# A change to a kernel

A Trainium2 kernel in raw Bass. Each change is traced through the code before it is run; then its result is given, and at the end why.

## The inputs

From the reference program:

~~~python
D_MODEL = 1024
BATCH = 1
SEQ = 256
DEPTH = 1
NSA_HEADS = 8
NSA_KV_HEADS = 2
NSA_HEAD_DIM = 64
CMP_BLOCK = 32
CMP_STRIDE = 16
CMP_HIDDEN = 256
SEL_BLOCK = 64
SEL_TOPK = 8
WINDOW = 512
Q_BLOCK = 64
FORCE_BONUS = 1e4
GLA_HEADS = 4
GLA_KEY_DIM = 64
GLA_VAL_DIM = 128
GLA_CHUNK = 64
GLA_GATE_RANK = 16
GLA_TAU = 16.0
ROPE_THETA = 500000.0
ROPE_DIM = NSA_HEAD_DIM // 4
N_EXPERTS = 32
TOP_K = 4
D_FF = 1024
SWIGLU_LIMIT = 7.0
SWIGLU_ALPHA = 1.702
EXPERT_BLOCK = 256
EPS = 1e-6
NEG_INF = -1e30
NSA_WIDTH = NSA_HEADS * NSA_HEAD_DIM
NSA_KV_WIDTH = NSA_KV_HEADS * NSA_HEAD_DIM
GLA_KEY_WIDTH = GLA_HEADS * GLA_KEY_DIM
GLA_WIDTH = GLA_HEADS * GLA_VAL_DIM
IN_SIZES = (NSA_WIDTH, NSA_KV_WIDTH, NSA_KV_WIDTH, NSA_KV_WIDTH, NSA_KV_WIDTH, NSA_KV_WIDTH, NSA_KV_WIDTH,
            NSA_HEADS * 3, GLA_KEY_WIDTH, GLA_KEY_WIDTH, GLA_WIDTH, GLA_GATE_RANK, GLA_WIDTH)
IN_WIDTH = sum(IN_SIZES)
kernel_name = 'hybrid_nsa_gla_moe_block'
~~~

The reference program's inputs, by name, type and shape:

~~~text
x: float32 [1, 256, 1024]
positions: int32 [1, 256]
norm1_g: float32 [1, 1024]
w_in: float32 [1, 1024, 2856]
nsa_q_norm_g: float32 [1, 64]
nsa_k_norm_g: float32 [1, 3, 64]
cmp_pos_k: float32 [1, 32, 64]
cmp_w1_k: float32 [1, 2048, 256]
cmp_w2_k: float32 [1, 256, 64]
cmp_pos_v: float32 [1, 32, 64]
cmp_w1_v: float32 [1, 2048, 256]
cmp_w2_v: float32 [1, 256, 64]
gla_w_gate: float32 [1, 16, 256]
gla_b_gate: float32 [1, 256]
gla_norm_g: float32 [1, 128]
w_out: float32 [1, 1024, 1024]
norm2_g: float32 [1, 1024]
w_router: float32 [1, 1024, 32]
b_router: float32 [1, 32]
w_gate_up: float32 [1, 32, 1024, 2048]
b_gate_up: float32 [1, 32, 2048]
w_down: float32 [1, 32, 1024, 1024]
b_down: float32 [1, 32, 1024]
~~~

## The kernel

This version passes the check below. Parts that the changes do not touch are left out, as marked.

~~~python
import math
import numpy as np
import concourse.bass as bass
from concourse import mybir
from contextlib import ExitStack
F32 = mybir.dt.float32
I32 = mybir.dt.int32
ALU = mybir.AluOpType
ACT = mybir.ActivationFunctionType
AX = mybir.AxisListType
P = 128
S, D = 256, 1024
NT = S // P
DK = D // P
DH = 64
HKV, G = 2, 4
HQ = HKV * G
NCMP, CST, CBL = 15, 16, 32
HID = 256
HKO = 32
NCW = HKO + NCMP
GH, DV, CH = 4, 128, 64
RANK = 16
GTAU = 16.0
E, TOPK, FF = 32, 4, 1024
CAP = 64
ROUNDS = S // CAP
EPS = 1e-6
NEG = -1e30
SCALE = DH ** -0.5
THETA, RD = 500000.0, 16
LIMIT, ALPHA = 7.0, 1.702
PROJ = [("w", 1024, 280), ("kv", 512, 512), ("q", 0, 512), ("gqk", 1304, 512), ("gv", 1816, 512), ("gr", 2344, 512)]
GLR_AT = 2328
NP = len(PROJ)
NF = NP + 4
NSLOT = 6
NRING = 10
PAIRS = ((0, 1), (4, 5), (6, 7), (2, 3), (8, 9))
NPAIR = len(PAIRS)
NSTEP = 5
FIRST, LAST = 3, 4
GROUPS = [-(-(E * (r + 1) - FIRST - LAST) // NSTEP) for r in range(ROUNDS)]
NPOS = NSTEP * GROUPS[-1] + FIRST + LAST + 1
SLOTW = 512 * DK
PIECES = 3
USES = NSTEP * PIECES // NPAIR
# ... lines 48 to 55 stand in the diff
QUARTERS = [(0, 0), (1, 0), (0, 1), (1, 1)]
N_SMALL = 10
N_LATE = 7
N_CONST = 20
FILLER = -3e38
MAGIC = 12582912.0
TWO_PI = (6.28125, 0.0019340515136718750, 2 * math.pi - 6.28125 - 0.0019340515136718750)
PI32 = 3.1415925
RSQRT_SEED = 1597463007.0
def heads_of(u):
    return HQ if UNITS[u][1] == 0 else HQ // 2
def exps_to(u):
    return sum(heads_of(n) for n in range(u + 1))
def decoder_layer(nc, x, positions, norm1_g, w_in, nsa_q_norm_g, nsa_k_norm_g, cmp_pos_k, cmp_w1_k, cmp_w2_k,
                  cmp_pos_v, cmp_w1_v, cmp_w2_v, gla_w_gate, gla_b_gate, gla_norm_g, w_out, norm2_g,
                  w_router, b_router, w_gate_up, b_gate_up, w_down, b_down, out):
    ctx = ExitStack()
    with ctx:
        place = [(nc.sbuf_base + 31) // 32 * 32]
        def at(name, shape, dt, offset):
            return nc.alloc_sbuf_tensor_at(name, shape, dt, offset=offset)
        def sb(name, shape, dt=F32):
            words = int(np.prod(shape[1:]))
            t = at(name, shape, dt, place[0])
            place[0] += (words * 4 + 31) // 32 * 32
            return t
        stage_at = place[0]
        stage = [sb(f"stage{i}", [P, SLOTW]) for i in range(NSLOT)]
        ident = sb("ident", [P, P])
        ones = sb("ones", [P, P])
        iota_i = sb("iota_i", [P, CAP], I32)
        iota_f = sb("iota_f", [P, CAP])
        posm = sb("posm", [P, NT, NPOS])
        gates4 = sb("gates4", [P, NT, NPOS])
        bias_t = sb("bias_t", [P, 2 * FF // P, E])
        rounds_f = sb("rounds_f", [P, 4])
        rounds_i = sb("rounds_i", [P, 1], I32)
        gt2 = sb("gt2", [P, 2 * DK])
        rs_y = sb("rs_y", [P, NT])
        xr = sb("xr", [P, NT, D])
        bdn = sb("bdn", [P, 512])
        gtt = sb("gtt", [P, S])
        extra = sb("extra", [P, SLOTW])
        spare = [place[0] + 4 * SLOTW * i for i in range(NRING - NSLOT - 1)]
        stage += [at(f"stage{NSLOT + i}", [P, SLOTW], F32, o) for i, o in enumerate(spare)]
        spare_end = place[0] + 4 * SLOTW * len(spare)
        eb = sb("eb", [P, NT, 256])
        en = sb("en", [P, NT, 256])
        es = sb("es", [P, NT, 256])
        loga = sb("loga", [P, NT, 256])
        kst = sb("kst", [P, 2, S])
        hid = sb("hid", [P, HID])
        hidt = sb("hidt", [P, 2, CH + NCW])
        qrt = sb("qrt", [P, G, S])
        assert place[0] <= spare[1]
        place[0] = spare[1]
        xt = sb("xt", [P, DK, S])
        qt = sb("qt", [P, G, S])
        sta = sb("sta", [P, 2, 3, DV])
        assert place[0] <= spare[2]
        place[0] = spare[2]
        pb_at = place[0]
        pb = sb("pb", [P, 2, HKV, 512])
        pt = sb("pt", [P, HKV, 512])
        kv = sb("kv", [P, NT, 512])
        assert place[0] <= spare_end
        place[0] = spare_end
        a_at = place[0]
        qdt = sb("qdt", [P, 2, S])
        kdt = sb("kdt", [P, 2, S])
        ats = sb("ats", [P, 2, NT, 2, P])
        b_at = place[0]
        gv = sb("gv", [P, NT, 512])
        gr = sb("gr", [P, NT, 512])
        stage.append(at(f"stage{NRING - 1}", [P, SLOTW], F32, a_at))
        assert place[0] == a_at + 4 * SLOTW
        slot_at = [stage_at + 4 * SLOTW * i for i in range(NSLOT)] + spare + [a_at]
        assert all(slot_at[b] == slot_at[a] + 4 * SLOTW for a, b in PAIRS)
        pairs = [at(f"pair{q}", [P, 2 * SLOTW], F32, slot_at[a]) for q, (a, b) in enumerate(PAIRS)]
        wrt = sb("wrt", [P, DK, E])
# ... lines 136 to 146 left out
        actf = sb("actf", [P, 4, 2, CAP])
        ys = sb("ys", [P, 512])
        onehot = sb("onehot", [P, NT, CAP])
        pgr = sb("pgr", [P, NT, 2, CAP])
        pgw = sb("pgw", [P, NT, 2, CAP])
        pgt = sb("pgt", [P, S])
        assert place[0] <= nc.sbuf_usable_end
        place[0] = shared
        rr = sb("rr", [P, NT, 12, DH])
        g12 = sb("g12", [P, 12, DH])
        vecs = sb("vecs", [1, 4 * DH + DV + E])
        gt = sb("gt", [P, NT, 24 + RANK])
        grows = sb("grows", [DK, P])
        grows2 = sb("grows2", [UP_PIECES, UP_K * P])
        glag = sb("glag", [P, DV])
        wgate = sb("wgate", [RANK + 1, 256])
        glrt = sb("glrt", [RANK + 1, S])
        w2 = sb("w2", [P, 2, 2, DH])
        cmask = sb("cmask", [P, 256])
        mc01 = sb("mc01", [P, NT, NCMP])
        mcneg = sb("mcneg", [P, NT, NCMP])
        tri = sb("tri", [P, P])
        after = sb("after", [P, P])
        blk2 = sb("blk2", [P, 2])
        gk0 = sb("gk0", [NCW, DH])
        kcn = sb("kcn", [NCW, DH])
        kcq = sb("kcq", [NCW, DH])
        vcs = sb("vcs", [NCW, DH])
        poss = sb("poss", [P, NT], I32)
        invf = sb("invf", [P, RD // 2])
        rope = sb("rope", [P, 5, NT, RD // 2])
        rtmp = sb("rtmp", [P, 4, 12, RD // 2])
        posl = sb("posl", [16, 2, P])
        post = sb("post", [P, 2, 16])
        kct = sb("kct", [P, NCMP])
        dect = sb("dect", [P, 2, 4])
        assert place[0] <= nc.sbuf_usable_end, (place[0], nc.sbuf_usable_end)
        junk = at("junk", [P, D], F32, pb_at)
        brow = at("brow", [E, 2 * FF], F32, pb_at)
        sq = at("sq", [P, 12, DH], F32, pb_at)
        tb = at("tb", [P, 2, 16, NCW], F32, a_at)
        kx = at("kx", [P, 2, HKV, P], F32, a_at + 6016)
        pcs = at("pcs", [P, NT, G, DH], F32, pb_at)
        sgr = at("sgr", [P, NT, 512], F32, shared)
        ot = at("ot", [P, DK, S], F32, a_at)
        gsq = at("gsq", [P, 2, 512], F32, shared + 4096)
        x1t = at("x1t", [P, DK, S], F32, b_at)
        sqx = gsq
        go = at("go", [P, NT, 512], F32, b_at)
        yout = at("yout", [P, NT, D], F32, yout_at)
        qd, kd, kstate = eb, en, es
        banks = [ctx.enter_context(nc.psum_tensor(f"bank{i}", [P, 512], F32)) for i in range(8)]
        up_banks, down_bank, x_bank = banks[4:6], banks[6], banks[7]
        st_used = [0]
        def stc(*shape):
            n = int(np.prod(shape))
            v = st[:, st_used[0]:st_used[0] + n]
            st_used[0] += n
            if len(shape) == 2:
                v = v.rearrange("p (a b) -> p a b", b=shape[1])
            if len(shape) == 3:
                v = v.rearrange("p (a b c) -> p a b c", b=shape[1], c=shape[2])
            return v
        ms_x, rs_x, nw_x, rq_x = stc(NT), stc(NT), stc(NT), stc(NT)
        ms_r, rs_r, nw_r = stc(NT, 12), stc(NT, 12), stc(NT, 12)
        ms_k, rs_k, nw_k = stc(1), stc(1), stc(1)
        ms_g, rs_g, nw_g = stc(NT, GH), stc(NT, GH), stc(NT, GH)
        ms_y, sd_y, nw_y, half_y = stc(NT), stc(NT), stc(NT), stc(NT)
        ms2 = stc(NT, 2)
        gsig = stc(NT, 24)
        cmax, cden = stc(NT, HQ), stc(NT, HQ)
        smax, sden, scoef = stc(len(UNITS), HQ), stc(len(UNITS), HQ), stc(len(UNITS), HQ)
        lg, lgm = stc(NT, E + TOPK), stc(NT, E + TOPK)
        top, msk, gate, lgr = stc(NT, 8), stc(NT, E), stc(NT, E), stc(NT, E)
        gsum, ntop = stc(NT), stc(NT)
        s = {n: ctx.enter_context(nc.semaphore("s_" + n)) for n in (
            "xin0 xin1 w_low grows1 grows g1_full g1t xt_full xt ms_x rsx proj_full proj small const act dve rope sin "
            "late rows_full gains glrw glrt_full glrt bias decay_full absz loga bexp dec qd qdt_full qdt at_full ats "
            "u_full sta sgr grg o_full gsq glaout kx_full kx post_full post tb h_full sigh hid ht_full hidt "
            "kc_full kcn kct_full kct gsg rn qt_full qt qr_ready qr_full qrt "
# ... lines 227 to 233 stand in the diff
            return w.rearrange("(k p) n -> p k n", p=P)
        def front_slot(i):
            width = 280 + RANK if i == 0 else 512
            return stage[i % NSLOT][:, 0:DK * width].rearrange("p (k n) -> p k n", k=DK)
        def comp_slot(i):
            return stage[i % NSLOT][:, 0:16 * HID].rearrange("p (k n) -> p k n", k=16)
        def front_arrived(eng, i):
            eng.wait_ge(s[f"stage{i % NSLOT}"], 16 * (i // NSLOT + 1))
        def front_loads(i):
            return len(range(i, NF, NSLOT)) if i < NSLOT else 0
        def piece(n, j):
            return j if n == 0 else PIECES * n - 1 + j
        def landed(eng, c, g=None):
            n = 16 * (c // NPAIR + 1)
# ... lines 248 to 254 stand in the diff
            eng.wait_ge(s[f"used{c % NPAIR}"], n if g is None else g * USES + n)
        def up_rows(q):
            return pairs[q].rearrange("p (k n) -> p k n", k=UP_K)
        def down_rows_of(q):
            return pairs[q].rearrange("p (k n) -> p k n", k=DN_K)
        def bc(ap, n):
            return ap.unsqueeze(len(ap.shape)).to_broadcast(list(ap.shape) + [n])
        w_up_v = w_gate_up[0].rearrange("e (j p i) n -> p e j (i n)", p=P, i=UP_K)
        w_dn_v = w_down[0].rearrange("e (p i) n -> p e (i n)", i=DN_K)
        def features(ti, k):
            j, i = k // UP_K, k % UP_K
            return xr[:, ti, UP_K * P * j:UP_K * P * (j + 1)].rearrange("p (q i) -> p i q", i=UP_K)[:, i, :]
        def source(e, j):
            return w_up_v[:, e, j, :] if j < UP_PIECES else w_dn_v[:, e, :]
        def half_columns(rows, half):
            return rows.rearrange("p (k b n) -> p k b n", b=2, n=512)[:, :, :, S * half:S * (half + 1)]
        def front_used(eng, i):
            if i < NP:
                eng.wait_ge(s["proj_full"], NT * (i + 1))
            elif i < NP + 2:
                eng.wait_ge(s["h_full"], i - NP + 1)
            else:
                eng.wait_ge(s["wo_full"], i - NP + 1)
        block = ctx.enter_context(nc.Block())
        @block.sync
        def _(sp):
            for ti in range(NT):
                sp.dma_start(xr[:, ti, :], x[0, ti * P:(ti + 1) * P, :]).then_inc(s[f"xin{ti}"], 16)
            w_in_v = split_k(w_in[0])
            for i in range(NF):
                if i >= NSLOT:
                    front_used(sp, i - NSLOT)
                if i < NP:
                    name, c0, width = PROJ[i]
                    src, dst = w_in_v[:, :, c0:c0 + width], front_slot(i)[:, :, 0:width]
                elif i < NP + 2:
                    src = split_k((cmp_w1_k, cmp_w1_v)[i - NP][0])
                    dst = comp_slot(i)
                else:
                    m = i - NP - 2
                    src, dst = split_k(w_out[0])[:, :, 512 * m:512 * (m + 1)], front_slot(i)
                if i == 0:
                    sp.dma_start(dst[:, 0:4, :], src[:, 0:4, :]).then_inc(s["w_low"], 16)
# ... lines 298 to 304 stand in the diff
            front_used(sp, NP)
            rows_in_place(0, 0, 0, 0, 2, "stage0")
            front_used(sp, NP + 1)
            rows_in_place(0, 0, 0, 2, 4, "ring0")
            front_used(sp, 4)
            rows_in_place(1, 0, 1, 0, 2, "stage4")
            sp.wait_ge(s["u_full"], 1)
            rows_in_place(2, 1, 0, 0, 2, "stage6")
            front_used(sp, 5)
            rows_in_place(1, 0, 1, 2, 4, "ring1")
            sp.wait_ge(s["o_full"], 1)
            rows_in_place(2, 1, 0, 2, 4, "ring2")
            sp.wait_ge(s["oc_half"], 3)
            rows_in_place(4, 0, 2, 0, 2, "down0")
            sp.wait_ge(s["wo_low"], 1)
            rows_in_place(3, 1, 1, 0, 1, "stage2")
            sp.wait_ge(s["wo_low"], 2)
            rows_in_place(3, 1, 1, 2, 3, "stage3")
            front_used(sp, NP + 2)
            rows_in_place(3, 1, 1, 1, 2, "stage2")
# ... lines 325 to 331 stand in the diff
            sp.wait_ge(s["used0"], 1)
            rows_in_place(0, 2, 0, 3, 4, "ring0")
            sp.wait_ge(s["rows_used"], 4)
# ... lines 335 to 351 stand in the diff
            sp.wait_ge(s["used0"], 2)
            rows_in_place(0, 2, 2, 3, 4, "ring0")
            sp.wait_ge(s["rows_used"], 13)
# ... lines 355 to 363 stand in the diff
                sp.wait_ge(s[f"used{c % NPAIR}"], g * USES + c // NPAIR)
            def expert_of(c):
                return (c + 1) // PIECES - (1 if (c + 1) % PIECES == UP_PIECES else 0)
            def fetch(c, g, expert):
                free(c, g)
                sp.dma_start(pairs[c % NPAIR][:], source(expert, (c + 1) % PIECES)).then_inc(s[f"ring{c % NPAIR}"], 16)
            first = 2 * NPAIR + PIECES
            with sp.Fori(0, groups) as g:
                experts = {d: sp.snap((g * NSTEP + d) % E, min_val=0, max_val=E - 1)
                           for d in sorted({expert_of(c) for c in range(first, first + NSTEP * PIECES)})}
                for c in range(first, first + NSTEP * PIECES):
                    fetch(c, g, experts[expert_of(c)])
            last = piece(FIRST + LAST - 1, 0)
            experts = {d: sp.snap((groups * NSTEP + d) % E, min_val=0, max_val=E - 1)
                       for d in range(expert_of(first), FIRST + LAST)}
            for c in range(first, last):
                fetch(c, groups, experts[expert_of(c)])
            this = experts[FIRST + LAST - 1]
            for j in range(UP_PIECES):
                free(last + j, groups)
                q = (last + j) % NPAIR
                rows_in_place(q, this, j, 0, 2, f"part{j}")
                rows_in_place(q, this, j, 2, 4, f"ring{q}")
            free(last + 2, groups)
            q = (last + 2) % NPAIR
            rows_in_place(q, experts[FIRST + LAST - 2], 2, 0, 2, "part2")
            rows_in_place(q, experts[FIRST + LAST - 2], 2, 2, 4, f"ring{q}")
            free(last + 3, groups)
            q = (last + 3) % NPAIR
            rows_in_place(q, this, 2, 0, 2, "part3")
            for half in range(2):
                sp.dma_start(half_columns(pairs[q][:, SLOTW:], half), half_columns(source(this, 2)[:, SLOTW:], half))\
                    .then_inc(s[f"tail{half + 1}"], 16)
            for half in range(2):
                for ti in range(NT):
                    sp.wait_ge(s["yout"], half * NT + ti + 1)
                    sp.wait_ge(s["yout_act"], half * NT + ti + 1)
                    sp.dma_start(out[0, ti * P:(ti + 1) * P, :].rearrange("p (b n) -> p b n", b=2)[:, :, S * half:S * (half + 1)],
                                 yout[:, ti, :].rearrange("p (b n) -> p b n", b=2)[:, :, S * half:S * (half + 1)])\
                        .then_inc(s["out"], 16)
            sp.wait_ge(s["out"], 16 * 2 * NT)
        @block.gpsimd
        def _(pool):
            c = [0]
            def step(ins):
                c[0] += 1
                ins.then_inc(s["const"], 1)
                pool.wait_ge(s["const"], c[0])
            def select(t, compare_op, fill, base, pattern, mult):
                step(nc.gpsimd.affine_select(out=t, in_=t, compare_op=compare_op, fill=fill, base=base,
                                             pattern=pattern, channel_multiplier=mult))
            step(nc.gpsimd.memset(ident[:], 0.0))
            select(ident[:], ALU.not_equal, 1.0, 0, [[-1, P]], 1)
            pool.dma_start(grows2[:], norm2_g[0].rearrange("(j q) -> j q", j=UP_PIECES)).then_inc(s["grows"], 16)
            step(nc.gpsimd.memset(glrt[:], 1.0))
            step(nc.gpsimd.memset(ones[:], 1.0))
            small = [
                (wgate[0:RANK, :], gla_w_gate[0]),
                (wgate[RANK:RANK + 1, :], gla_b_gate[0:1, :]),
                (poss[:], positions[0].rearrange("(t p) -> p t", p=P)),
                (vecs[:, 0:DH], nsa_q_norm_g[0:1, :]),
                (vecs[:, DH:4 * DH], nsa_k_norm_g.rearrange("o b d -> o (b d)")),
                (vecs[:, 4 * DH:4 * DH + DV], gla_norm_g[0:1, :]),
                (vecs[:, 4 * DH + DV:], b_router[0:1, :]),
                (brow[:], b_gate_up[0]),
                (posl[:, 0, :], cmp_pos_k[0].rearrange("(c i) d -> c (i d)", i=2)),
                (posl[:, 1, :], cmp_pos_v[0].rearrange("(c i) d -> c (i d)", i=2)),
            ]
            late = [
                (w2[:, 0, :, :], split_k(cmp_w2_k[0])),
                (w2[:, 1, :, :], split_k(cmp_w2_v[0])),
                (wrt[:].rearrange("p (j i) e -> p j (i e)", i=UP_K), w_router[0].rearrange("(j p i) e -> p j (i e)", p=P, i=UP_K)),
            ] + [(bdn[r * E:(r + 1) * E, :], b_down[0][:, 512 * (r % 2):512 * (r % 2) + 512]) for r in range(4)]
            assert len(small) == N_SMALL and len(late) == N_LATE
            pool.wait_ge(s["stage0"], 16)
            pool.wait_ge(s["ms_x"], 2)
            for dst, src in small:
                pool.dma_start(dst, src, allow_slow_non_contiguous=True).then_inc(s["small"], 16)
            for dst, src in late:
                pool.dma_start(dst, src, allow_slow_non_contiguous=True).then_inc(s["late"], 16)
# ... lines 444 to 461 left out
        def _(act):
# ... lines 463 to 617 left out
            def root(ti):
                act.wait_ge(s["sd"], 2 * ti + 1)
                nc.scalar.activation(sd_y[:, ti:ti + 1], ms2[:, ti, 1:2], ACT.Sqrt, scale=1.0 / D,
# ... lines 621 to 645 left out
            def glu_out(c, g=None):
                consumed(act, c, g)
                nc.scalar.copy(gu[:, 0, :].rearrange("p (i q) -> p q i", i=FQ),
                               up_banks[0][:].rearrange("p (q i) -> p q i", i=FQ)).then_inc(s["gu_hi"], 1)
# ... lines 650 to 697 left out
        def _(dve):
# ... lines 699 to 751 left out
            link(V.tensor_scalar(ms_x, ms_x, 1.0 / D, EPS, ALU.mult, ALU.add))
# ... lines 753 to 977 left out
            def half_square(ti):
                dve.wait_ge(s["sqy"], 2 * ti + 1)
                V.tensor_scalar(half_y[:, ti:ti + 1], ms2[:, ti, 0:1], 1.0 / D, EPS, ALU.mult, ALU.add).then_inc(s["sd"], 1)
            def root(ti):
# ... lines 982 to 984 left out
                link(V.scalar_tensor_tensor(out=ms_y[:, c], in0=ms2[:, ti, 1:2], scalar=1.0 / D, in1=half_y[:, c],
# ... lines 986 to 1041 left out
            def lin_out(c, g=None):
                consumed(dve, c, g)
                V.tensor_copy(gu[:, 1, :].rearrange("p (i q) -> p q i", i=FQ),
                              up_banks[1][:].rearrange("p (q i) -> p q i", i=FQ)).then_inc(s["gu_lo"], 1)
# ... lines 1046 to 1100 left out
            for half in range(2):
                cols = slice(S * half, S * (half + 1))
                for ti in range(NT):
                    dve.wait_ge(s["comb"], last_step * NT + (half * NT + ti + 1))
                    V.tensor_copy(yout[:, ti, 512:D][:, cols], banks[2 * ti + 1][:, cols]).then_inc(s["yout"], 1)
        @block.tensor
        def _(pe):
# ... lines 1108 to 1121 left out
            def project(n, part=None):
                name, c0, width = PROJ[n // NT]
                piece, ti = n // NT, n % NT
                if part != 1:
# ... lines 1126 to 1134 left out
                for k in range(DK) if part is None else range(4 * part, 4 * part + 4):
                    last = mm(banks[PROJ_BANKS[n]][:, 0:width], xt[:, k, ti * P:(ti + 1) * P],
                              front_slot(piece)[:, k, 0:width], start=k == 0, stop=k == DK - 1)
                if part != 0:
# ... lines 1139 to 1217 left out
            for k in range(2 * FF // P):
                rows = brow[:].rearrange("e (a q b i) -> e a b i q", a=2, b=2, i=FQ)[:, k // 8, k // FQ % 2, k % FQ, :]
# ... lines 1220 to 1400 left out
            def project_out(q, first, end):
# ... lines 1402 to 1409 left out
                elif q >= 2 and first == 0:
                    last.then_inc(s["wo_low"], 1)
# ... lines 1412 to 1485 left out
            def up_row(j, kk, w):
                k = UP_K * j + kk
                for a in range(2):
                    cols = w[:, kk, FF * a:FF * (a + 1)].rearrange("p (q b i) -> p b q i", b=2, i=FQ)
                    for b in range(2):
                        last = mm(up_banks[a][b * CAP:(b + 1) * CAP, :].rearrange("p (q i) -> p q i", i=FQ), xs[:, k, :],
                                  cols[:, b], start=k == 0, stop=k == DK - 1)
                return last
            def up_piece(j, c):
                w = up_rows(c % NPAIR)
                for kk in range(UP_K):
                    last = up_row(j, kk, w)
                last.then_inc(s[f"used{c % NPAIR}"], 1)
            def down_row(kk, row):
                for b in range(2):
                    last = mm(down_bank[b * CAP:(b + 1) * CAP, :], actf[:, kk % FQ, kk // FQ, :],
                              row[:, 512 * b:512 * (b + 1)], start=kk == 0, stop=kk == DN_K - 1)
                return last
            def slots(n):
                pe.wait_ge(s["pgw"], n + 1)
                for ti in range(NT):
                    last = tp(x_bank[:, ti * P:(ti + 1) * P], pgw[:, ti].rearrange("p a n -> p (a n)"), ident[:])
                last.then_inc(s["slots"], 1)
            def turn(n):
                for a, told in ((0, "gu_hi"), (1, "gu_lo")):
                    pe.wait_ge(s[told], n + 1)
                    for c in range(4):
                        last = tp(up_banks[a][:, c * P:(c + 1) * P], gu[:, a, c * P:(c + 1) * P], ident[:])
                    last.then_inc(s["up_t"], 1)
            def combine(n):
                pe.wait_ge(s["ys"], n + 1)
                pe.wait_ge(s["pgt"], n + 1)
                for ti in range(NT):
                    for m in range(2):
                        last = mm(banks[2 * ti + m][:], pgt[m * CAP:(m + 1) * CAP, ti * P:(ti + 1) * P],
                                  ys[m * CAP:(m + 1) * CAP, :], start=False, stop=True, skip_group_check=True)
                    last.then_inc(s["comb"], 1)
            keep_rows(4, 6)
            pe.wait_ge(s["x1t"], 4)
            for half, b in enumerate((x_bank, banks[6])):
                for ti in range(NT):
                    pe.wait_ge(s["onehot" if ti else "oh_first"], 1)
                    for m in range(2):
                        cols = xr[:, ti, 512 * m:512 * (m + 1)].rearrange("p (q h i) -> p h q i", h=2, i=2)[:, half]
                        last = mm(b[m * CAP:(m + 1) * CAP, 0:256].rearrange("p (q i) -> p q i", i=2), onehot[:, ti, :],
                                  cols, start=ti == 0, stop=ti == NT - 1)
                last.then_inc(s["xfill"], 1)
            for half, b in enumerate((x_bank, banks[6])):
                pe.wait_ge(s["xg_first"], half + 1)
                cols = xg[:, 256 * half:256 * (half + 1)].rearrange("p (q i) -> p i q", i=2)
                for c in range(2):
                    last = tp(b[:, c * P:(c + 1) * P], cols[:, c, :], ident[:])
                last.then_inc(s["xt_first"], 1)
            pe.wait_ge(s["xs_first"], 1)
            pe.wait_ge(s["stage0"], 16 * (front_loads(0) + 1))
            up_row(0, 0, up_rows(0)).then_inc(s["rows_used"], 1)
            up_row(0, 1, up_rows(0)).then_inc(s["rows_used"], 1)
            pe.wait_ge(s["xs"], 1)
            landed(pe, 0)
            up_row(0, 2, up_rows(0)).then_inc(s["rows_used"], 1)
            up_row(0, 3, up_rows(0)).then_inc(s["used0"], 1)
            pe.wait_ge(s["stage4"], 16 * (front_loads(4) + 1))
            up_row(1, 0, up_rows(1))
            up_row(1, 1, up_rows(1)).then_inc(s["rows_used"], 1)
            landed(pe, 1)
            up_row(1, 2, up_rows(1))
            up_row(1, 3, up_rows(1)).then_inc(s["used1"], 1)
            pe.wait_ge(s["xs"], 1)
            gather(1)
            turn(0)
            gather_turned(1)
            pe.wait_ge(s["gates4"], 1)
            pe.wait_ge(s["cnt_full"], 1)
            pe.wait_ge(s["rounds"], 1)
            for ti in range(NT):
                last = tp(banks[6][:, ti * P:(ti + 1) * P], gates4[:, ti, 0:ROUNDS * E], ident[:])
            last.then_inc(s["gt_full"], 1)
            keep_rows(6, 8)
            pe.wait_ge(s["xs"], 2)
            pe.wait_ge(s["lin_in"], 1)
            pe.wait_ge(s["stage6"], 16)
            up_row(0, 0, up_rows(2)).then_inc(s["rows_used"], 1)
            up_row(0, 1, up_rows(2)).then_inc(s["rows_used"], 1)
            landed(pe, 2)
            up_row(0, 2, up_rows(2)).then_inc(s["rows_used"], 1)
            up_row(0, 3, up_rows(2)).then_inc(s["used2"], 1)
            pe.wait_ge(s["stage2"], 16 * (front_loads(2) + 2))
            up_row(1, 0, up_rows(3))
            up_row(1, 1, up_rows(3)).then_inc(s["rows_used"], 1)
            pe.wait_ge(s["stage3"], 16 * (front_loads(3) + 1))
            landed(pe, 3)
            up_row(1, 2, up_rows(3))
# ... lines 1578 to 1589 stand in the diff
                turn(it)
                pe.wait_ge(s["xs"], it + 2)
                slots(it - 1)
                combine(it - 1)
            between(1)
            groups = pe.value_load(rounds_i[0:1, 0:1], min_val=GROUPS[0], max_val=GROUPS[-1])
            def up(n, it, g):
                pe.wait_ge(s["xs"], it + 1)
                pe.wait_ge(s["lin_in"], it)
                for j in range(UP_PIECES):
                    arrived(pe, piece(n, j), g)
                    up_piece(j, piece(n, j))
            def down(n, it, g):
                c = piece(n, UP_PIECES)
                pe.wait_ge(s["actf"], it)
                arrived(pe, c, g)
                for kk in range(DN_K):
                    last = down_row(kk, down_rows_of(c % NPAIR)[:, kk, :])
                last.then_inc(s[f"used{c % NPAIR}"], 1)
# ... lines 1609 to 1631 stand in the diff
                up(n, it, g)
                gather(it + 1)
                down(n, it, g)
                between(it)
            with pe.Fori(0, groups) as g:
                for r in range(NSTEP):
                    step(FIRST + r, g * NSTEP + (FIRST + r), g)
            pe.wait_ge(s["gtt"], 1)
            pe.wait_ge(s["late"], 16 * N_LATE)
            gated_bias()
            for r in range(LAST - 1):
                step(FIRST + r, groups * NSTEP + (FIRST + r), groups)
            n = FIRST + LAST - 1
            last_step = groups * NSTEP + n
            pe.wait_ge(s["xs"], last_step + 1)
            pe.wait_ge(s["lin_in"], last_step)
            for j in range(UP_PIECES):
                c = piece(n, j)
                pe.wait_ge(s[f"part{j}"], 16 * (ALL_PARTS[j] + 1))
                up_row(j, 0, up_rows(c % NPAIR))
                up_row(j, 1, up_rows(c % NPAIR))
                arrived(pe, c, groups)
                up_row(j, 2, up_rows(c % NPAIR))
                up_row(j, 3, up_rows(c % NPAIR)).then_inc(s[f"used{c % NPAIR}"], 1)
            slots(last_step - 1)
            turn(last_step)
            c = piece(n, 2)
            pe.wait_ge(s["actf"], last_step)
            pe.wait_ge(s["part2"], 16 * (ALL_PARTS[2] + 1))
            for kk in range(FQ):
                down_row(kk, down_rows_of(c % NPAIR)[:, kk, :])
            arrived(pe, c, groups)
            for kk in range(FQ, DN_K):
                last = down_row(kk, down_rows_of(c % NPAIR)[:, kk, :])
            last.then_inc(s[f"used{c % NPAIR}"], 1)
            pe.wait_ge(s["pgt"], last_step)
            slots(last_step)
            pe.wait_ge(s["actf"], last_step + 1)
            def last_down(half, j):
                w = half_columns(pairs[(c + 1) % NPAIR], half)
                for i in range(FQ):
                    kk = FQ * j + i
                    for b in range(2):
                        last = mm(up_banks[half][b * CAP:(b + 1) * CAP, 0:S], sig[:, i, j, :], w[:, kk, b, :],
                                  start=kk == 0, stop=kk == DN_K - 1)
                return last
            def combine_last(half):
                pe.wait_ge(s["ys"], last_step + (half + 1))
                pe.wait_ge(s["pgt"], last_step + 1)
                cols = slice(S * half, S * (half + 1))
                for ti in range(NT):
                    if half:
                        pe.wait_ge(s["yout_act"], ti + 1)
                        pe.wait_ge(s["yout"], ti + 1)
                    for m in range(2):
                        last = mm(banks[2 * ti + m][:, cols], pgt[m * CAP:(m + 1) * CAP, ti * P:(ti + 1) * P],
                                  ys[m * CAP:(m + 1) * CAP, cols], start=False, stop=True, skip_group_check=True)
                    last.then_inc(s["comb"], 1)
            pe.wait_ge(s["part3"], 16 * (ALL_PARTS[3] + 1))
            last_down(0, 0)
            combine(last_step - 1)
            last_down(1, 0)
            pe.wait_ge(s["tail1"], 16)
            last_down(0, 1).then_inc(s["down_last"], 1)
            combine_last(0)
            pe.wait_ge(s["tail2"], 16)
            last_down(1, 1).then_inc(s["down_last"], 1)
            combine_last(1)
def kernel(x, positions, norm1_g, w_in, nsa_q_norm_g, nsa_k_norm_g, cmp_pos_k, cmp_w1_k, cmp_w2_k,
           cmp_pos_v, cmp_w1_v, cmp_w2_v, gla_w_gate, gla_b_gate, gla_norm_g, w_out, norm2_g,
           w_router, b_router, w_gate_up, b_gate_up, w_down, b_down):
    import concourse.bacc as bacc
    from concourse.bass_utils import run_bass_kernel_spmd
    inputs = {
        "x": x, "positions": positions, "norm1_g": norm1_g, "w_in": w_in, "nsa_q_norm_g": nsa_q_norm_g,
        "nsa_k_norm_g": nsa_k_norm_g, "cmp_pos_k": cmp_pos_k, "cmp_w1_k": cmp_w1_k, "cmp_w2_k": cmp_w2_k,
        "cmp_pos_v": cmp_pos_v, "cmp_w1_v": cmp_w1_v, "cmp_w2_v": cmp_w2_v, "gla_w_gate": gla_w_gate,
        "gla_b_gate": gla_b_gate, "gla_norm_g": gla_norm_g, "w_out": w_out, "norm2_g": norm2_g,
        "w_router": w_router, "b_router": b_router, "w_gate_up": w_gate_up, "b_gate_up": b_gate_up,
        "w_down": w_down, "b_down": b_down,
# ... lines 1712 to 1715 left out
    y = nc.dram_tensor("y", (1, S, D), F32, kind="ExternalOutput").ap()
# ... lines 1717 to 1719 left out
~~~

## The check

Each version is built for the chip and then run in the instruction-level simulator with its race detector on. The run must end, and the outputs must be finite and agree with the reference within bounds. A version can fail by a data race, a semaphore race, a deadlock, NaN or inf, wrong values, a read of memory that it has not written, or a refusal by the build. The simulator fills memory that was never written with NaN and refuses most reads of bytes that still belong to an earlier tile. The race detector takes semaphore waits and drains, with what follows from them, as order. Queue order serves between TensorE's matmuls and transposes, except in the row-tile case below; on another engine it does not order a compute instruction's write after an earlier compute instruction's read, whatever the distance. It also counts as data races, when nothing orders them, two engines on one PSUM bank and 32-partition quadrant, reads included; two matmuls from different row tiles of one tiling mode into one bank and quadrant; and two Pool instructions in which different Q7 cores both read or both write the same 16 partitions, the cores being counted from each operand's start partition. A wait on an engine's compute instruction covers its earlier compute instructions. Most reads of SBUF or PSUM bytes last written under another tensor's name are refused, padding included.

## Change 1, to the kernel above

~~~diff
--- before.py
+++ after.py
@@ -48,8 +48,9 @@
 UP_PIECES = 2
 UP_K, DN_K = DK // UP_PIECES, DK
 ROWW = 2 * FF
-PARTS = {5: (0, 3), 6: (1, 1), 7: (2, 3), 8: (3, 1), 10: (0, 6), 11: (1, 2), 12: (2, 4)}
-ALL_PARTS = (6, 2, 4, 1)
+PARTS = {5: ("part0", 3), 6: ("part1", 1), 7: ("stage6", 3), 8: ("part3", 1), 9: ("down0", 2), 10: ("part0", 6), 11: ("part1", 2),
+         12: ("part2", 1)}
+ALL_PARTS = (6, 2, 1, 1)
 FQ = DN_K // 2
 PROJ_BANKS = [4, 5, 6, 7, 4, 5, 6, 7, 6, 7, 6, 7]
 UNITS = [(0, 0, 0), (1, 0, 0), (0, 1, 0), (0, 1, 1), (1, 1, 0), (1, 1, 1)]
@@ -227,7 +228,7 @@
             "sc_full soft nmax pexp scaled pt_full pts pv_full cs_full csub cexp pc pct_full pct oc_half "
             "ot ot_late goT_full ot_gla wo_full x1 sqy sd x1t_full x1t rt_full msk ntop gexp gate gates4 pos_full cnt_full "
             "rounds gt_full gtt yout yout_act down_last out "
-            "stage0 stage1 stage2 stage3 stage4 stage5 stage6 down0 wo_low "
+            "stage0 stage1 stage2 stage3 stage4 stage5 stage6 down0 down1 wo_low "
             "ring0 ring1 ring2 ring3 ring4 part0 part1 part2 part3 rows_used used0 used1 used2 used3 used4 xfill oh_first xg_first xt_first xrows xturn xs_first xs oh gu_hi gu_lo up_t glu_in lin_in clamp lin_mul sigm "
             "actf onehot pgr pgw slots pgt ys comb tail1 tail2 ").split()}
         def split_k(w):
@@ -248,7 +249,7 @@
             eng.wait_ge(s[f"ring{c % NPAIR}"], n if g is None else g * (16 * USES) + n)
         def arrived(eng, c, g=None):
             if c in PARTS:
-                eng.wait_ge(s[f"part{PARTS[c][0]}"], 16 * PARTS[c][1])
+                eng.wait_ge(s[PARTS[c][0]], 16 * PARTS[c][1])
             landed(eng, c, g)
         def consumed(eng, c, g=None):
             n = c // NPAIR + 1
@@ -298,7 +299,7 @@
                     dst, src = dst[:, 4:DK, :], src[:, 4:DK, :]
                 sp.dma_start(dst, src).then_inc(s[f"stage{i % NSLOT}"], 16)
                 if i == NP + 2:
-                    sp.dma_start(extra[:], source(0, 2)[:, SLOTW:]).then_inc(s["down0"], 16)
+                    sp.dma_start(extra[:], source(1, 2)[:, SLOTW:]).then_inc(s["down1"], 16)
             def rows_in_place(q, e, j, first, end, told):
                 cols = slice(ROWW * first, ROWW * end)
                 sp.dma_start(pairs[q][:, cols], source(e, j)[:, cols]).then_inc(s[told], 16)
@@ -325,7 +326,7 @@
             front_used(sp, NP + 3)
             rows_in_place(3, 1, 1, 3, 4, "ring3")
             sp.wait_ge(s["rt_full"], NT)
-            rows_in_place(4, 3, 1, 2, 4, "ring4")
+            rows_in_place(4, 0, 2, 2, 4, "ring4")
             for i in range(3):
                 sp.wait_ge(s["rows_used"], i + 1)
                 rows_in_place(0, 2, 0, i, i + 1, "part0")
@@ -335,17 +336,22 @@
             rows_in_place(1, 2, 1, 0, 2, "part1")
             sp.wait_ge(s["used1"], 1)
             rows_in_place(1, 2, 1, 2, 4, "ring1")
-            for i in range(3):
-                sp.wait_ge(s["rows_used"], i + 5)
-                rows_in_place(2, 1, 2, i, i + 1, "part2")
+            sp.wait_ge(s["rows_used"], 5)
+            rows_in_place(2, 1, 2, 0, 1, "stage6")
+            sp.wait_ge(s["rows_used"], 6)
+            rows_in_place(2, 1, 2, 1, 2, "stage6")
+            sp.wait_ge(s["rows_used"], 7)
+            rows_in_place(2, 4, 1, 2, 3, "ring2")
             sp.wait_ge(s["used2"], 1)
-            rows_in_place(2, 1, 2, 3, 4, "ring2")
+            rows_in_place(2, 4, 1, 3, 4, "part2")
             sp.wait_ge(s["rows_used"], 8)
             rows_in_place(3, 3, 0, 0, 2, "part3")
             sp.wait_ge(s["used3"], 1)
             rows_in_place(3, 3, 0, 2, 4, "ring3")
             sp.wait_ge(s["rows_used"], 9)
-            rows_in_place(4, 3, 1, 0, 2, "ring4")
+            rows_in_place(4, 3, 1, 0, 2, "down0")
+            sp.wait_ge(s["used4"], 1)
+            rows_in_place(4, 3, 1, 2, 4, "ring4")
             for i in range(3):
                 sp.wait_ge(s["rows_used"], i + 10)
                 rows_in_place(0, 2, 2, i, i + 1, "part0")
@@ -355,9 +361,8 @@
             rows_in_place(1, 4, 0, 0, 2, "part1")
             sp.wait_ge(s["used1"], 2)
             rows_in_place(1, 4, 0, 2, 4, "ring1")
-            for i in range(2):
-                sp.wait_ge(s["rows_used" if i == 0 else "used2"], 14 if i == 0 else 2)
-                rows_in_place(2, 4, 1, 2 * i, 2 * i + 2, "ring2" if i else "part2")
+            sp.wait_ge(s["rows_used"], 14)
+            rows_in_place(2, 4, 1, 0, 2, "ring2")
             sp.wait_ge(s["rounds"], 1)
             groups = sp.value_load(rounds_i[0:1, 0:1], min_val=GROUPS[0], max_val=GROUPS[-1])
             def free(c, g):
@@ -1578,12 +1583,12 @@
             up_row(1, 3, up_rows(3)).then_inc(s["used3"], 1)
             gather(2)
             pe.wait_ge(s["actf"], 1)
-            pe.wait_ge(s["down0"], 32)
-            for kk in range(FQ):
+            pe.wait_ge(s["down0"], 16)
+            landed(pe, 4)
+            for kk in range(DN_K):
                 last = down_row(kk, down_rows_of(4)[:, kk, :])
-            last.then_inc(s["rows_used"], 1)
-            for kk in range(FQ, DN_K):
-                last = down_row(kk, extra[:, D * (kk - FQ):D * (kk - FQ + 1)])
+                if kk == FQ - 1:
+                    last.then_inc(s["rows_used"], 1)
             last.then_inc(s["used4"], 1)
             def between(it):
                 gather_turned(it + 1)
@@ -1609,23 +1614,24 @@
             pe.wait_ge(s["xs"], 3)
             pe.wait_ge(s["lin_in"], 2)
             landed(pe, 5)
-            pe.wait_ge(s["part0"], 16 * PARTS[5][1])
+            pe.wait_ge(s[PARTS[5][0]], 16 * PARTS[5][1])
             for kk in range(UP_K):
                 up_row(0, kk, up_rows(0)).then_inc(s["rows_used" if kk < UP_K - 1 else "used0"], 1)
             landed(pe, 6)
-            pe.wait_ge(s["part1"], 16 * PARTS[6][1])
+            pe.wait_ge(s[PARTS[6][0]], 16 * PARTS[6][1])
             up_row(1, 0, up_rows(1))
             up_row(1, 1, up_rows(1)).then_inc(s["rows_used"], 1)
             up_row(1, 2, up_rows(1))
             up_row(1, 3, up_rows(1)).then_inc(s["used1"], 1)
             gather(3)
             pe.wait_ge(s["actf"], 2)
-            landed(pe, 7)
-            pe.wait_ge(s["part2"], 16 * PARTS[7][1])
-            for kk in range(DN_K):
+            pe.wait_ge(s[PARTS[7][0]], 16 * PARTS[7][1])
+            for kk in range(FQ):
                 last = down_row(kk, down_rows_of(2)[:, kk, :])
-                if kk == FQ - 1:
-                    last.then_inc(s["rows_used"], 1)
+            last.then_inc(s["rows_used"], 1)
+            pe.wait_ge(s["down1"], 16)
+            for kk in range(FQ, DN_K):
+                last = down_row(kk, extra[:, D * (kk - FQ):D * (kk - FQ + 1)])
             last.then_inc(s["used2"], 1)
             between(2)
             def step(n, it, g):
~~~

### Trace

1. The diff in order.
- `PARTS` now carries semaphore names, gains c=9, and moves c=7 to `stage6` and c=12 to `part2` count 1; `ALL_PARTS[2]` goes from 4 to 1.
- The semaphore `down1` is added.
- `arrived` waits on the name held in `PARTS`.
- `extra` receives expert 1's down half instead of expert 0's, told by `down1`.
- Pair 4's second half first receives expert 0's down rows (`ring4`).
- SP refills pair 2: rows 0 and 1 of expert 1's down on `stage6`, row 2 of expert 4's piece 1 on `ring2`, row 3 on `part2`.
- Pair 4's refill is split into `down0` and, after `used4`, `ring4`.
- The later refill of pair 2 is one DMA of rows 0-1 on `ring2`.
- PE: down 0 reads pair 4 whole; down 1 reads half of pair 2 and then `extra`.

2. Piece numbering. `piece(0,j)=j` and `piece(n,j)=3n-1+j`, so up 0 is c=0,1, up 1 is c=2,3, down 0 is c=4, up 2 is c=5,6, down 1 is c=7, up 3 is c=8,9, down 2 is c=10, and up 4 is c=11,12. `expert_of` agrees: c=4 gives 1-1=0, c=7 gives 2-1=1, c=9 gives 3, c=12 gives 4. Pair 4 serves c=4,9 and pair 2 serves c=2,7,12.

3. Do the columns fit? `ROWW`=2048 and `SLOTW`=512*8=4096. `rows_in_place(q,e,j,2,4)` covers 4096..8191, which in the down view (8 rows of 1024) is kk 4..7. Rows 0-1 of pair 4 hold kk 0..3 of expert 0 (`rows_in_place(4, 0, 2, 0, 2, "down0")`), and the new `rows_in_place(4, 0, 2, 2, 4, "ring4")` supplies kk 4..7. For down 1, row 0 and row 1 of pair 2 hold kk 0..3, and `extra` holds `source(1, 2)[:, SLOTW:]`, which is kk 4..7. PE indexes `extra[:, D*(kk-FQ):...]` from 0 to 4095. The data match.

4. Running count of `rows_used` on PE. c=0 gives 1,2,3; c=1 gives 4; c=2 gives 5,6,7; c=3 gives 8; the middle of down 0 gives 9; c=5 gives 10,11,12; c=6 gives 13; the middle of down 1 gives 14. The moved increment in down 0, `if kk == FQ - 1`, still falls after kk 3, and the one in down 1 falls after the first loop. All SP thresholds keep their meaning.

5. Pair 2: can a refill overtake a reader? Row 0 waits for 5, row 1 for 6, row 2 for 7, row 3 for `used2`>=1, which `up_row(0, 3, up_rows(2))` gives. Each increment rides on the matmul that ends the row's reads, and the TensorE page of the Trainium skill states that matmuls start and complete in program order, so the earlier halves are covered. Rows 0-1 are rewritten with expert 4 after 14, when kk 0..3 of down 1 are done. The removed `used2`>=2 wait guarded rows 2-3, which down 1 no longer reads and which already hold expert 4. No overlap is left open there.

6. `stage6`. The first DMA brings 16, met by `pe.wait_ge(s["stage6"], 16)`. The next two are issued only after `rows_used` 5 and 6, which come after that wait. They bring 48, and `PARTS[7]=("stage6",3)` asks 48, the whole sum. Could partial counts meet it? The DMA page warns that two transfers in flight on one semaphore can make an intermediate value misleading; 48 is the total of everything issued, so it cannot be met early. `NSLOT`=6, so the front loads never touch `stage6`.

7. `ring2`. c=2 asks 16; the next increment is issued after `rows_used` 7, after `landed(pe, 2)`. Row 2 brings 32, rows 0-1 bring 48. Is a wait on 32 left? `landed(pe, 7)` is gone, and no printed one remains. c=12 asks 16*(12//5+1)=48, all three, plus `part2`>=16 for row 3. Two `ring2` transfers may overlap, but again only their full sum is awaited. The next DMA on pair 2, c=17, passes `free` with `used2`>=3, and c=12 is the third use after c=2 and c=7. In the loop's later trips `landed` adds `g*48`, three uses per group (c=17,22,27), so the base of 48 carries over.

8. `ring4` and `down0`. c=4 asks `down0`>=16 and `ring4`>=16. The second `down0` DMA is issued after `rows_used` 9, past the first wait; the second `ring4` DMA is issued after `used4`>=1, past `landed(pe, 4)`. c=9 asks 32 of each, exactly the totals. Pair 4's first half is overwritten after kk 3, its second after the whole of down 0. The front no longer adds to `down0`, which fits 16 and not 32. For c=14, `free` asks `used4`>=2, given after c=9.

9. `part2` at the tail. `ALL_PARTS[2]`=1 makes the last wait 16*(1+1)=32: one early DMA and the final `rows_in_place(..., "part2")`. c=12 on a later trip finds `part2`>=16 already true, while `ring2`>=g*48+48 does the work. `part0` stays 6 (three for c=5, three for c=10), `part1` 2, `part3` 1.

10. Does the new `sp.wait_ge(s["used4"], 1)` block the queue in a cycle? It sits before the loads of c=10 and c=11 and before c=9's second half. PE reaches `used4` needing c=0..3, down 0's two halves, `gather(2)` and `actf`. All those DMAs are issued earlier: the `ring4` load follows `rt_full`, and down 0's first half follows `oc_half`. c=5 to c=8 are also issued before it. Down 1 needs `stage6` 48, issued at `rows_used` 5 and 6, and `down1`, issued in the front. No cycle appears.

11. `extra` stays live until down 1. Its write is at the old place, its bytes are not in any pair (`slot_at` uses `spare`, which starts after it), and `pe.wait_ge(s["down1"], 16)` precedes the reads. Whether another name aliases it lies in lines 136 to 146, left out. Pair 4's second half is written at the old point after `rt_full`, with the same bytes and under the same name, so its relation to earlier tensors at `a_at` and `b_at` is unchanged; only the source differs.

12. `extra` and the pairs are SBUF operands for matmul, the same kind as before; the banks and start/stop flags of `down_row` are unchanged. One extra semaphore is small beside 256, and the printed name list is well below that.

13. Weighing: every threshold equals the sum of the increments issued by then, and every overwrite follows its reader. The riskiest new access is the early write of expert 4's rows 2-3 into pair 2 while down 1 is pending; it closes because down 1 takes kk 4..7 from `extra` after `down1`. What remains is an unseen alias of `extra`. The forecast is a pass.

Verdict before the run: it passes the check (chance of passing: 88 in 100).

### Result

The version passed the check. It also gave the right result on a Trainium2 chip.

## Why change 1 passed

A near version failed with a semaphore race:

~~~text
SemaphoreRace: SP (I-214) increments semaphore 216:s_ring2 from 16 to 32 and is not ordered after PE (I-2876)'s wait for it >= 16, which can be met by SP (I-186) (incremented it to 16) and also by this update: on hardware the wait may pass after either.
~~~

From that version to this one:

~~~diff
--- before.py
+++ after.py
@@ -49,7 +49,7 @@
 UP_K, DN_K = DK // UP_PIECES, DK
 ROWW = 2 * FF
-PARTS = {5: ("part0", 3), 6: ("part1", 1), 7: ("stage6", 2), 8: ("part3", 1), 9: ("down0", 2), 10: ("part0", 6), 11: ("part1", 2),
-         12: ("part2", 2)}
-ALL_PARTS = (6, 2, 2, 1)
+PARTS = {5: ("part0", 3), 6: ("part1", 1), 7: ("stage6", 3), 8: ("part3", 1), 9: ("down0", 2), 10: ("part0", 6), 11: ("part1", 2),
+         12: ("part2", 1)}
+ALL_PARTS = (6, 2, 1, 1)
 FQ = DN_K // 2
 PROJ_BANKS = [4, 5, 6, 7, 4, 5, 6, 7, 6, 7, 6, 7]
@@ -340,7 +340,7 @@
             rows_in_place(2, 1, 2, 0, 1, "stage6")
             sp.wait_ge(s["rows_used"], 6)
-            rows_in_place(2, 1, 2, 1, 2, "ring2")
+            rows_in_place(2, 1, 2, 1, 2, "stage6")
             sp.wait_ge(s["rows_used"], 7)
-            rows_in_place(2, 4, 1, 2, 3, "part2")
+            rows_in_place(2, 4, 1, 2, 3, "ring2")
             sp.wait_ge(s["used2"], 1)
             rows_in_place(2, 4, 1, 3, 4, "part2")
@@ -1626,5 +1626,4 @@
             gather(3)
             pe.wait_ge(s["actf"], 2)
-            landed(pe, 7)
             pe.wait_ge(s[PARTS[7][0]], 16 * PARTS[7][1])
             for kk in range(FQ):
~~~

The easiest place to break is `ring2` while up 1 still waits on it. PE does `landed(pe, 2)`, a wait for `ring2` >= 16, only after giving `rows_used` 5 and 6. SP does not itself wait for the first `ring2` load to land, so it may add to `ring2` again only after `rows_used` 7, which `up_row(0, 2, up_rows(2))` gives behind that wait.

The passing version keeps to this: row 1 is told by `rows_in_place(2, 1, 2, 1, 2, "stage6")`, and the next `ring2` load follows `sp.wait_ge(s["rows_used"], 7)`. `stage6` is safe because its wait for 16 comes before `rows_used` 5.

The near version sent row 1 on `ring2` after `rows_used` 6. I-214 is likely that load, I-186 the earlier `rows_in_place(2, 1, 0, 2, 4, "ring2")`, and I-2876 likely `landed(pe, 2)`. The rule behind the message: an increment that a wait does not count but that can help meet it is a race when it is ordered neither after that wait nor after the increments that the wait counted. The DMA page of the Trainium skill gives the danger: two DMAs in flight on one semaphore can fill its count before the first has landed. Wrong data from the near version on a chip: not run.

Moving the names also moved counts: `PARTS[7]` now asks `stage6` 48 and c=12 asks `part2` 16, while c=12's wait for `ring2` stays at 48.

The trace in hindsight. The forecast was right. Step 7 decided it: the next `ring2` increment is "issued after `rows_used` 7, after `landed(pe, 2)`". Step 6 made the same check for `stage6`.

Step 12 left a gap. The printed list has 156 names, but the message numbers `ring2`, the 117th, as 216; numbered in order, the last, `tail2`, is likely 255, so 256 semaphores leave no room for another name. The pass settles that `down1` fits.

Step 13 named the early write of expert 4's rows as riskiest; the near run points to the `ring2` increment instead. Step 11 left an alias of `extra` to left-out lines; the checked run reported none.

To carry over. When a buffer is refilled in parts while its old contents are still being consumed, check for each load that the `rows_used` or `used` count releasing it is given after the consumer's earlier wait on the semaphore the load increments, or that the load is ordered after the increments which that wait counts, not merely after the bytes are free.
